# A change to a kernel

A Trainium2 kernel in raw Bass. Each change is traced through the code before it is run; then its result is given, and at the end why.

## The inputs

From the reference program:

~~~python
D_MODEL = 1024
BATCH = 1
SEQ = 128
DEPTH = 1
DEC_BATCH = 1
DEC_SEQ = 512
PAST_LEN = 128
GRID_W = 64
D_MIX = D_MODEL
GLA_HEADS = 4
GLA_WIDTH = D_MIX // 2
GLA_DV = GLA_WIDTH // GLA_HEADS
GLA_DK = GLA_DV // 2
GLA_LOWRANK = 16
GLA_GATE_NORM = 16.0
GLA_CHUNK = 64
SGU_WIDTH = D_MIX - GLA_WIDTH
SGU_GROUPS = 4
SGU_CH = SGU_WIDTH // SGU_GROUPS
SGU_CHUNK = 128
N_EXPERTS = 16
EC_CAPACITY_FACTOR = 2
D_EXPERT = 2048
EPS = 1e-6
QK_W = GLA_HEADS * GLA_DK
OFF_Q = 0
OFF_K = OFF_Q + QK_W
OFF_V = OFF_K + QK_W
OFF_G = OFF_V + GLA_WIDTH
OFF_AF = OFF_G + GLA_WIDTH
OFF_AB = OFF_AF + GLA_LOWRANK
OFF_U = OFF_AB + GLA_LOWRANK
OFF_SV = OFF_U + SGU_WIDTH
D_IN = OFF_SV + SGU_WIDTH
kernel_name = "hybrid_gla_sgu_ecmoe_diffusion_step"
_drawn_inputs = setup_inputs
def setup_inputs(seed: int = 0) -> dict:
    key = jax.random.key(seed)
    ks = jax.random.split(key, 32)
    f32 = jnp.float32
    nrm = lambda i, shape, s: jax.random.normal(ks[i], shape, f32) * s
    st_shape = (DEC_BATCH, DEPTH, GLA_HEADS, GLA_DK, GLA_DV)
    return {
        "x_prompt": nrm(0, (BATCH, SEQ, D_MODEL), 1.0),
        "x_sample": nrm(1, (DEC_BATCH, DEC_SEQ, D_MODEL), 1.0),
        "state_gla_fwd": nrm(2, st_shape, 0.5),
        "state_gla_bwd": nrm(3, st_shape, 0.5),
        "c": nrm(4, (DEC_BATCH, D_MODEL), 1.0),
        "c_ctx": nrm(5, (D_MODEL,), 1.0),
        "ada_w": nrm(6, (DEPTH, D_MODEL, 6 * D_MODEL), 0.5 * D_MODEL ** -0.5),
        "ada_b": nrm(7, (DEPTH, 6 * D_MODEL), 0.02),
        "norm1_w": 1.0 + nrm(8, (DEPTH, D_MODEL), 0.02),
        "w_in": nrm(9, (DEPTH, D_MODEL, D_IN), D_MODEL ** -0.5),
        "gla_wa2_f": nrm(10, (DEPTH, GLA_LOWRANK, QK_W), GLA_LOWRANK ** -0.5),
        "gla_ba_f": nrm(11, (DEPTH, QK_W), 0.1),
        "gla_wa2_b": nrm(12, (DEPTH, GLA_LOWRANK, QK_W), GLA_LOWRANK ** -0.5),
        "gla_ba_b": nrm(13, (DEPTH, QK_W), 0.1),
        "gla_norm_w": 1.0 + nrm(14, (DEPTH, GLA_DV), 0.02),
        "sgu_norm_w": 1.0 + nrm(15, (DEPTH, SGU_WIDTH), 0.02),
        "sgu_ws": nrm(16, (DEPTH, SGU_GROUPS, SGU_CHUNK, SGU_CHUNK), SGU_CHUNK ** -0.5),
        "sgu_bs": 1.0 + nrm(17, (DEPTH, SGU_GROUPS, SGU_CHUNK), 0.02),
        "w_out": nrm(18, (DEPTH, D_MIX, D_MODEL), D_MIX ** -0.5),
        "norm2_w": 1.0 + nrm(19, (DEPTH, D_MODEL), 0.02),
        "router_w": nrm(20, (DEPTH, D_MODEL, N_EXPERTS), D_MODEL ** -0.5),
        "exp_w1": nrm(21, (DEPTH, N_EXPERTS, D_MODEL, D_EXPERT), D_MODEL ** -0.5),
        "exp_w3": nrm(22, (DEPTH, N_EXPERTS, D_MODEL, D_EXPERT), D_MODEL ** -0.5),
        "exp_w2": nrm(23, (DEPTH, N_EXPERTS, D_EXPERT, D_MODEL), D_EXPERT ** -0.5),
        "final_norm_w": 1.0 + nrm(24, (D_MODEL,), 0.02),
    }
def setup_inputs(seed=0):
    import zlib
    import numpy as np
    out = dict(_drawn_inputs(seed))
    spreads = {}
    factors = {'state_gla_fwd': 8.0,
     'state_gla_bwd': 8.0,
     'gla_norm_w': 8.0,
     'sgu_norm_w': 8.0,
     'sgu_bs': 8.0,
     'norm2_w': 8.0,
     'final_norm_w': 2.873}
    for name, (base, spread) in spreads.items():
        noise = np.random.default_rng([zlib.crc32(name.encode()), seed]).standard_normal(out[name].shape)
        drawn = base * np.exp(spread * noise) if base else spread * noise
        out[name] = __import__('jax').numpy.asarray(drawn.astype(out[name].dtype))
    for name, factor in factors.items():
        out[name] = (out[name] * factor).astype(out[name].dtype)
    return out
~~~

## The kernel

This version passes the check below. Parts that the changes do not touch are left out, as marked.

~~~python
from contextlib import ExitStack
import numpy as np
import concourse.bass as bass
from concourse import mybir
ALU = mybir.AluOpType
ACT = mybir.ActivationFunctionType
F32 = mybir.dt.float32
I32 = mybir.dt.int32
U32 = mybir.dt.uint32
AX_X = mybir.AxisListType.X
P = 128
D = 1024
KT = D // P
SAMPLE, PROMPT = 512, 128
TILES = (SAMPLE + PROMPT) // P
ST = SAMPLE // P
TOK = SAMPLE + PROMPT
HEADS, DK, DV = 4, 64, 128
CH = 64
CHUNKS = TOK // CH
SCH = SAMPLE // CH
# ... lines 22 to 24 left out
EXPERTS = 16
FE = 2048
CAP_S, CAP_P = 2 * SAMPLE // EXPERTS, 2 * PROMPT // EXPERTS
SLOTS = CAP_S + CAP_P
# ... lines 29 to 31 left out
COL_QK, COL_V, COL_G, COL_A, COL_U, COL_SV = 0, 512, 1024, 1536, 1568, 2080
BANKS = 8
CHUNK_F = 4096
RING = 6
TRUNK_RING = 3
V_ADAB, V_C, V_CCTX, V_N1, V_N2, V_BS, V_BA, V_GLAW, V_ROWS = 0, 48, 56, 64, 72, 80, 84, 88, 89
SHIFT1, SCALE1, GATE1, SHIFT2, SCALE2, GATE2 = 0, 8, 16, 24, 32, 40
def shape_constants():
# ... lines 40 to 42 left out
    ident = np.eye(P, dtype=np.float32)
# ... lines 44 to 54 left out
def job_numbers():
# ... lines 56 to 63 left out
    names += [("kd", t) for t in range(TILES)] + [("ds", n) for n in range(CHUNKS)]
# ... lines 65 to 87 left out
            names += [("out", t - 2, 1)]
        if t >= 3:
            names += [("logit", t - 3)]
    names += [("pS",), ("pP",), ("slots",), ("X", 0), ("X", 1)]
# ... lines 92 to 98 stand in the diff
    b = ROLE_BANK[role]
    return TRUNK_IN_BANK[b] + ROLES[b].index(role) + 1 + expert * len(ROLES[b])
# ... lines 101 to 108 stand in the diff
                            ("in", COL_SV)] + ADA[8:12] + [("out", 0), ("out", 512)])
CHUNK_OF = {c: n for n, c in enumerate(TRUNK_CHUNKS)}
EXPERT_SLOT = [3, 4, 5, 1, 2, 0]
LOADS_BEFORE = [len([n for n in range(len(TRUNK_CHUNKS)) if n % TRUNK_RING == s]) if s < TRUNK_RING else 0
                for s in range(RING)]
EXPERT_LOADS = 12
def trunk_kernel(nc, x_prompt, x_sample, s0_f, s0_b, c, c_ctx, ada_w, ada_b, norm1_w, w_in, wa2_f, ba_f,
                 wa2_b, ba_b, gla_norm_w, sgu_norm_w, sgu_ws, sgu_bs, w_out, norm2_w, router_w, w1, w3, w2,
                 final_norm_w, table, pos_row, pos_col, y_prompt, y_sample, new_f, new_b):
    with ExitStack() as ctx:
        def sb(name, cols):
            return ctx.enter_context(nc.sbuf_tensor(name, [P, cols], F32))
        def sem(name):
            return ctx.enter_context(nc.semaphore(name))
        ring = sb("ring", RING * CHUNK_F)
        consts = sb("consts", 3 * P + TOK)
        ident = consts[:, 0:P]
# ... lines 126 to 129 left out
        silu_c = sb("silu_c", PART * KT)[:].rearrange("p (k w) -> p k w", w=PART)
# ... lines 131 to 135 left out
        x = sb("x", TILES * D)[:].rearrange("p (t d) -> p t d", t=TILES)
        feat = sb("feat", TILES * D)
# ... lines 138 to 143 left out
        up = TRUNK_RING * CHUNK_F
        q = ring[:, up:up + 2560].rearrange("p (h n) -> p h n", h=HEADS)
        k = ring[:, up + 2560:up + 5120].rearrange("p (h n) -> p h n", h=HEADS)
        v = ring[:, up + 5120:up + 7680].rearrange("p (t n) -> p t n", t=TILES)
# ... lines 148 to 151 left out
        both = sb("both", 15872)
# ... lines 153 to 177 left out
        top_val = both[0:EXPERTS, 10976:11072]
        top_rows = both[0:EXPERTS, 11072:11584].rearrange("p (i n) -> p i n", i=4)
        xe = both[:, 0:768].rearrange("p (k n) -> p k n", k=KT)
        xe_rows = both[0:SLOTS, 1536:2560]
        h_rows = both[:, 3584:5120].rearrange("p (r n) -> p r n", r=3)
        h = both[:, 5120:6656].rearrange("p (f n) -> p f n", f=FE // P)
        silu_h = both[:, 6656:7680].rearrange("p (b n) -> p b n", b=2)
        slot_tok = both[:, 7680:7696].bitcast(U32)
        slot_prob = both[:, 7712:7744].rearrange("p (i e) -> p i e", i=2)
        prob_now = both[:, 7744:7746]
        slot_out_p = both[:, 7746:7762].bitcast(U32)
        final_w = both[:, 8192:9216]
        last_rows = both[0:SLOTS, 9216:10240]
# ... lines 191 to 201 stand in the diff
        xn2_dram = nc.dram_tensor("xn2_dram", [TOK, D], F32, kind="Internal").ap()
        acc_dram = nc.dram_tensor("acc_dram", [TOK, D], F32, kind="Internal").ap()
        psum_filled = [sem(f"psum_filled{b}") for b in range(BANKS)]
        psum_stored = [sem(f"psum_stored{b}") for b in range(BANKS)]
        slot_loaded = [sem(f"slot_loaded{s}") for s in range(RING)]
        w13_read = sem("w13_read")
# ... lines 208 to 215 stand in the diff
        last_recip = sem("last_recip")
        last_rs = sem("last_rs")
        last_scaled = sem("last_scaled")
# ... lines 219 to 240 left out
        vec_expert_step = sem("vec_expert_step")
# ... lines 242 to 277 left out
        top_rows_ready = sem("top_rows_ready")
# ... lines 279 to 284 left out
        def bank(n):
            return psum[:, n % BANKS, :]
# ... lines 287 to 295 left out
        def stored(ins, n):
            ins.then_inc(psum_stored[n % BANKS], 1)
        def role_bank(role):
            return psum[:, ROLE_BANK[role], :]
        def wait_role_filled(eng, role, expert):
            eng.wait_ge(psum_filled[ROLE_BANK[role]], role_count(role, expert))
        def wait_role_stored(eng, role, expert):
            eng.wait_ge(psum_stored[ROLE_BANK[role]], role_count(role, expert))
        def wait_role_free(pe, role, expert):
            pe.wait_ge(psum_stored[ROLE_BANK[role]], role_count(role, expert) - 1)
        def role_filled(ins, role):
            ins.then_inc(psum_filled[ROLE_BANK[role]], 1)
        def role_stored(ins, role):
            ins.then_inc(psum_stored[ROLE_BANK[role]], 1)
# ... lines 310 to 314 left out
        def wait_expert_chunk(pe, m, expert):
            slot = EXPERT_SLOT[m % RING]
            pe.wait_ge(slot_loaded[slot], 16 * (LOADS_BEFORE[slot] + m // RING + 1) + expert * (16 * EXPERT_LOADS // RING))
            return chunk(slot)
        def wait_trunk_chunk_read(sp, n):
            name, col = TRUNK_CHUNKS[n]
            if name == "ada":
                wait_filled(sp, JOB["adaR", col // 512])
            elif name == "in":
                last = {COL_QK: ("qkP",), COL_V: ("v", TILES - 1), COL_G: ("g", TILES - 1),
                        COL_U: ("u", TILES - 1), COL_SV: ("sv", TILES - 1)}[col]
                wait_filled(sp, JOB[last])
            else:
                wait_filled(sp, JOB["out", TILES - 1, col // 512])
        def wait_expert_chunk_read(sp, m, expert):
            back, m = (1, m + EXPERT_LOADS) if m < 0 else (0, m)
            when = expert - back
            if m < 6:
                sp.wait_ge(w13_read, m + 1 + when * 6)
            elif m < 8:
                wait_role_filled(sp, ("R1_2", "R3_2")[m - 6], when)
# ... lines 336 to 342 stand in the diff
        in_k = w_in[0].rearrange("(k p) n -> p k n", p=P)
        out_k = w_out[0].rearrange("(k p) n -> p k n", p=P)
        vec_sources = [(V_C, c.rearrange("a (k n) -> (a k) n", n=P)), (V_CCTX, c_ctx.rearrange("(k n) -> k n", n=P)),
# ... lines 346 to 350 left out
        def _(sp):
            sp.dma_start(ident, table[:, 0:P]).then_inc(ident_loaded, 16)
            for row, src in vec_sources[:4]:
                sp.dma_start(vec_rows[row:row + src.shape[0], 0:src.shape[1]], src).then_inc(vecs_loaded, 16)
            for n, (name, col) in enumerate(TRUNK_CHUNKS):
                if n >= TRUNK_RING:
                    wait_trunk_chunk_read(sp, n - TRUNK_RING)
                src = {"ada": ada_k, "in": in_k, "out": out_k}[name][:, :, col:col + 512]
                sp.dma_start(chunk(n % TRUNK_RING).rearrange("p (k n) -> p k n", k=KT), src)\
                    .then_inc(slot_loaded[n % TRUNK_RING], 16)
                if n == 0:
                    for t in range(ST):
                        sp.dma_start(x[:, t, :], sample_x[:, t, :]).then_inc(x_loaded[t], 16)
                    sp.dma_start(x[:, ST, :], prompt_x).then_inc(x_loaded[ST], 16)
                if n == 4:
                    sp.dma_start(consts[:, P:], table[:, P:3 * P + TOK]).then_inc(consts_loaded, 16)
                if n == 11:
                    sp.wait_ge(qe_ready, 1)
                    sp.wait_ge(ke_ready, 1)
                    sp.dma_start(states[0:DK, 0, :, :], s0_f[0, 0].rearrange("h d e -> d h e"))\
                        .then_inc(s0_loaded, 16)
                    sp.dma_start(states[DK:P, SCH - 1, :, :], s0_b[0, 0].rearrange("h d e -> d h e"))\
                        .then_inc(s0_loaded, 16)
                if n == 16:
                    sp.wait_ge(fin_ready, 1)
                    sp.dma_start(new_f[0, 0].rearrange("h d e -> d h e"), fin[0:DK, :, :]).then_inc(state_saved, 16)
                    sp.dma_start(new_b[0, 0].rearrange("h d e -> d h e"), fin[DK:P, :, :]).then_inc(state_saved, 16)
            def load_expert_chunk(m, expert):
                slot = EXPERT_SLOT[m % RING]
                if m < 8:
                    which, k2 = EXPERT_CHUNKS[m]
# ... lines 382 to 388 stand in the diff
            sp.wait_ge(o_ready, TILES)
            for m in range(RING):
                if m >= 3:
                    wait_trunk_chunk_read(sp, {3: 16, 4: 17, 5: 18}[m])
                load_expert_chunk(m, 0)
            for m in range(RING, EXPERT_LOADS):
                wait_expert_chunk_read(sp, m - RING, 0)
                load_expert_chunk(m, 0)
            with sp.Fori(1, LAST) as expert:
                for m in range(EXPERT_LOADS):
                    wait_expert_chunk_read(sp, m - RING, expert)
                    load_expert_chunk(m, expert)
            for m in range(EXPERT_LOADS):
                if m == 9:
                    sp.wait_ge(acc_saved, 16 * (TILES + LAST))
                    for t in OUT_ORDER:
                        sp.dma_start(x[:, t, :], acc_dram[t * P:(t + 1) * P, :]).then_inc(acc_loaded[t], 16)
                wait_expert_chunk_read(sp, m - RING, LAST)
                load_expert_chunk(m, LAST)
            for i, t in enumerate(OUT_ORDER):
                sp.wait_ge(y_ready, i + 1)
                dst = (y_sample.rearrange("b (t p) d -> p (b t) d", p=P)[:, t, :] if t < ST
                       else y_prompt.rearrange("b p d -> p (b d)"))
                sp.dma_start(dst, y_out[:, t, :]).then_inc(y_saved, 16)
            sp.wait_ge(y_saved, 16 * TILES)
            sp.wait_ge(state_saved, 32)
            sp.wait_ge(last_saved, 32)
        @block.gpsimd
        def _(pool):
            nc.gpsimd.memset(silu_c, 0.0).then_inc(silu_c_zeroed, 1)
            rows = pos_row.rearrange("(t h) n -> h t n", h=2)
            for half in range(2):
                pool.dma_start(pos_r[64 * half:64 * half + 64, :, :], rows[half:half + 1].to_broadcast([64, ST, 512]))\
# ... lines 422 to 426 left out
            for gr in range(4):
                lo = gr * PART
                pool.dma_start(a_up[lo:lo + LOWRANK, :, 0:DK], wa2_f[0].rearrange("r (h n) -> r h n", n=DK)).then_inc(wa_loaded, 16)
                pool.dma_start(a_up[lo + LOWRANK:lo + 2 * LOWRANK, :, DK:P], wa2_b[0].rearrange("r (h n) -> r h n", n=DK))\
# ... lines 431 to 439 left out
            def gather(expert):
                pool.indirect_dma_start(out=xe_rows, out_offset=None, in_=xn2_dram,
                                        in_offset=bass.IndirectOffsetOnAxis(ap=slot_tok[0:SLOTS, expert:expert + 1], axis=0))\
                    .then_inc(gathered, 16)
            wait_filled(pool, JOB["slots",])
            nc.gpsimd.memset(xe[:, :, SLOTS:PADDED], 0.0).then_inc(xe_zeroed, 1)
            pool.dma_start(final_w, final_norm_w.rearrange("(a n) -> a n", a=1).to_broadcast([P, D])).then_inc(final_loaded, 16)
# ... lines 447 to 450 left out
            gather(1)
            for expert in range(LAST):
                if expert + 2 < EXPERTS:
# ... lines 454 to 460 stand in the diff
            pool.wait_ge(acc_saved, 16 * (TILES + LAST))
            pool.indirect_dma_start(out=last_rows, out_offset=None, in_=acc_dram,
                                    in_offset=bass.IndirectOffsetOnAxis(ap=slot_tok[0:SLOTS, LAST:EXPERTS], axis=0))\
# ... lines 464 to 466 left out
            pool.indirect_dma_start(out=y_sample.rearrange("b n d -> (b n) d"),
                                    out_offset=bass.IndirectOffsetOnAxis(ap=slot_tok[0:CAP_S, LAST:EXPERTS], axis=0),
                                    in_=last_out[0:CAP_S, :], in_offset=None).then_inc(last_saved, 16)
            pool.wait_ge(last_moved, 1)
            pool.indirect_dma_start(out=y_prompt.rearrange("b n d -> (b n) d"),
                                    out_offset=bass.IndirectOffsetOnAxis(ap=slot_out_p[0:CAP_P, LAST:EXPERTS], axis=0),
                                    in_=last_out_p, in_offset=None).then_inc(last_saved, 16)
        @block.tensor
        def _(pe):
            def ada_product(c5):
# ... lines 477 to 479 left out
                for i in range(2):
                    for gr in range(4):
                        kt = 4 * i + gr
                        mm = nc.tensor.matmul(bank(n)[gr * PART:(gr + 1) * PART, :], silu_c[:, kt, :], w[:, kt, :],
                                              start=(i == 0), stop=(i == 1))
                filled(mm, n)
            def ada_turn(c5):
# ... lines 487 to 489 left out
                for j in range(4):
                    mm = nc.tensor.transpose(bank(n)[:, j * P:(j + 1) * P], ada_rows[:, c5 % 2, j * P:(j + 1) * P], ident)
# ... lines 492 to 589 left out
            for t in range(TILES):
# ... lines 591 to 595 left out
                for hd in range(HEADS):
                    for half, n in enumerate(jobs):
                        rows = slice(half * CH, (half + 1) * CH)
# ... lines 599 to 655 left out
            def mix_turn(t):
                pe.wait_ge(o_ready, t + 1)
                pe.wait_ge(s_ready, TILES)
                for half in range(2):
                    n = JOB["mT", t, half]
                    wait_bank_free(pe, n)
                    src = o_tok[:, t % 2, :] if half == 0 else s[:, t, :]
# ... lines 663 to 730 left out
            for t in range(ST):
                mm = nc.tensor.transpose(bank(n)[0:EXPERTS, t * P:(t + 1) * P], probs[:, t, 0:EXPERTS], ident)
# ... lines 733 to 735 left out
            filled(nc.tensor.transpose(bank(n)[0:EXPERTS, 0:P], probs[:, ST, 0:EXPERTS], ident), n)
            pe.wait_ge(top_rows_ready, 1)
            n = JOB["slots",]
            wait_bank_free(pe, n)
            for i in range(4):
                mm = nc.tensor.transpose(bank(n)[:, i * EXPERTS:(i + 1) * EXPERTS], top_rows[:, i, :], ident[0:EXPERTS, 0:EXPERTS])
            filled(mm, n)
            def turn_xe(out, half):
                for j in range(4):
                    kt = 4 * half + j
                    mm = nc.tensor.transpose(out[:, j * SLOTS:(j + 1) * SLOTS], xe_rows[:, kt * P:(kt + 1) * P], ident[0:SLOTS, 0:SLOTS])
# ... lines 747 to 750 left out
                wait_bank_free(pe, n)
                filled(turn_xe(bank(n), half), n)
            pe.wait_ge(xe_zeroed, 1)
# ... lines 754 to 834 stand in the diff
            with pe.Fori(0, LAST) as expert:
                expert_products(expert)
            expert_products(LAST, last=True)
        @block.scalar
        def _(act):
# ... lines 840 to 844 left out
            for row, src in vec_sources[4:]:
                act.dma_start(vec_rows[row:row + src.shape[0], 0:src.shape[1]], src).then_inc(vecs_loaded, 16)
# ... lines 847 to 853 left out
            stored(nc.scalar.copy(wsT, bank(n).rearrange("p (g n) -> p g n", g=GROUPS)), n)
            def store_ada_rows(first, end):
                for c5 in range(first, end):
# ... lines 857 to 860 left out
                    stored(nc.scalar.copy(ada_rows[:, c5 % 2, :], bank(n)), n)
# ... lines 862 to 883 left out
            for m in range(5):
                n = JOB["qkS", m] if m < 4 else JOB["qkP",]
                wait_filled(act, n)
                for mm in ([m] if m < 4 else range(4)):
                    dst, scale = (q, DK ** -0.5) if mm < 2 else (k, 1.0)
                    for hh in range(2):
                        for half in range(2):
                            src = bank(n)[hh * DK:(hh + 1) * DK, :] if m < 4 else bank(n)[hh * DK:(hh + 1) * DK, mm * P:(mm + 1) * P]
                            hd = 2 * (mm % 2) + hh
                            lo, hi = (0, SAMPLE) if m < 4 else (SAMPLE, TOK)
# ... lines 894 to 926 left out
            for ck in range(CHUNKS):
                n = JOB["ds", ck]
                wait_filled(act, n)
                src = bank(n).rearrange("p (h e) -> p h e", h=HEADS)
                if ck < SCH:
                    moves = [(slice(0, DK), ck + 1)] * (ck + 1 < SCH) + [(slice(DK, P), ck - 1)] * (ck > 0)
# ... lines 933 to 945 left out
            for t in range(TILES):
                n = JOB["sv", t]
                wait_filled(act, n)
                stored(nc.scalar.activation(s_vn(t), bank(n), ACT.Gelu_apprx_tanh), n)
# ... lines 950 to 952 left out
            def mix_store(t):
# ... lines 954 to 959 left out
                stored(nc.scalar.activation(mixT[:, t % 2, 0:4, :], bank(n).rearrange("p (k n) -> p k n", k=4), ACT.Identity,
# ... lines 961 to 963 left out
                stored(nc.scalar.copy(mixT[:, t % 2, 4:8, :], bank(n).rearrange("p (k n) -> p k n", k=4)), n)
# ... lines 965 to 969 left out
            for t in range(TILES + 3):
                if 1 <= t <= TILES:
# ... lines 972 to 975 left out
                    stored(nc.scalar.copy(o_tok[:, (t - 1) % 2, :], bank(n)), n)
                    act.wait_ge(o_recip, t)
                    nc.scalar.activation(stats[:, 108:112], stats[:, 104:108], ACT.Sqrt).then_inc(o_rs, 1)
                    if t == 1:
                        for qd in range(4):
                            n = JOB["g1", qd]
                            wait_filled(act, n)
# ... lines 983 to 993 stand in the diff
                    if t > 3:
                        wait_filled(act, JOB["logit", t - 4])
                    stored(nc.scalar.copy(h2T[:, 0:4, :], bank(n).rearrange("p (k n) -> p k n", k=4)), n)
                if 2 <= t < TILES + 2:
                    norm2(t - 2)
# ... lines 999 to 1026 stand in the diff
            for i, t in enumerate(OUT_ORDER):
                act.wait_ge(acc_loaded[t], 16)
                nc.scalar.activation(y_out[:, t, :], x[:, t, :], ACT.Square, accum_out=stats[:, 130 + i:131 + i]).then_inc(y_squared, 1)
            act.wait_ge(y_recip, 1)
            nc.scalar.activation(stats[:, 140:140 + TILES], stats[:, 135:135 + TILES], ACT.Sqrt).then_inc(y_rs, 1)
            for half in range(2):
                act.wait_ge(last_half, half + 1)
                nc.scalar.activation(last_sq, last_rows[:, half * 512:half * 512 + 512], ACT.Square,
                                     accum_out=stats[0:SLOTS, 145 + half:146 + half]).then_inc(last_squared, 1)
                act.wait_ge(last_squared, half + 1)
            act.wait_ge(last_recip, 1)
            nc.scalar.activation(stats[0:SLOTS, 148:149], stats[0:SLOTS, 147:148], ACT.Sqrt).then_inc(last_rs, 1)
            act.wait_ge(last_scaled, 1)
            nc.scalar.copy(last_out_p, last_out[CAP_S:SLOTS, :]).then_inc(last_moved, 1)
        @block.vector
        def _(dve):
# ... lines 1043 to 1047 left out
            def mean_recip(out, sums, width, then, own=link):
                own(nc.vector.tensor_scalar(out, sums, 1.0 / width, EPS, ALU.mult, ALU.add))
# ... lines 1050 to 1052 left out
            stored(nc.vector.tensor_copy(vecs[:, 0:V_ROWS], bank(n)[:, 0:V_ROWS]), n)
            dve.wait_ge(pos_loaded, 48)
            for t in range(ST):
                dve.wait_ge(x_loaded[t], 16)
                nc.vector.tensor_tensor(x[:, t, 0:512], x[:, t, 0:512], pos_r[:, t, :], ALU.add)
                nc.vector.tensor_tensor(x[:, t, 512:D], x[:, t, 512:D], pos_c, ALU.add).then_inc(x_pos_ready, 1)
# ... lines 1059 to 1061 left out
            mean_recip(stats[:, 5:10], stats[:, 0:5], D, x_recip)
            dve.wait_ge(x_rs, 1)
            for t in range(TILES):
                nc.vector.tensor_scalar(xn[:, t, :], x[:, t, :], stats[:, 10 + t:11 + t], None, ALU.mult).then_inc(xn_ready, 1)
            def store_mod(first, end):
                for c5 in range(first, end):
                    n = JOB["adaT", c5]
                    wait_filled(dve, n)
                    dst = mod[:, 4 * c5:4 * c5 + 4, :]
# ... lines 1071 to 1073 left out
                    nc.vector.tensor_tensor(dst, dst, vecs[:, V_ADAB + 4 * c5:V_ADAB + 4 * c5 + 4, None].to_broadcast([P, 4, 2]),
                                            ALU.add).then_inc(mod_summed, 1)
# ... lines 1076 to 1121 left out
            nc.vector.tensor_tensor(cum4[DK:P], cum4[DK:P], z4[DK:P], ALU.add).then_inc(cum_ready, 1)
# ... lines 1123 to 1128 left out
            nc.vector.tensor_tensor(q2, q2, z, ALU.mult).then_inc(qe_ready, 1)
            dve.wait_ge(exp_rem, 1)
            nc.vector.tensor_tensor(rem, k2, rem, ALU.mult).then_inc(kdT_ready, 1)
            dve.wait_ge(exp_neg, 1)
            dve.wait_ge(kdT_ready, 1)
            nc.vector.tensor_tensor(k2, k2, cum, ALU.mult).then_inc(ke_ready, 1)
# ... lines 1135 to 1141 left out
            for ck in range(CHUNKS):
                wait_stored(dve, JOB["ds", ck])
            def advance(rows, dst, src, ck):
                for hd in range(HEADS):
                    ins = nc.vector.scalar_tensor_tensor(dst[rows, hd, :], src[rows, hd, :], chunk_decay[rows, hd, ck:ck + 1],
# ... lines 1147 to 1167 left out
            for t in range(TILES):
# ... lines 1169 to 1172 left out
                for gr in range(GROUPS):
                    cols = slice(gr * P, (gr + 1) * P)
                    ins = nc.vector.scalar_tensor_tensor(s[:, t, cols], sgu_sq[:, cols], vecs[:, V_BS + gr:V_BS + gr + 1],
# ... lines 1176 to 1187 left out
            def head_norm(t):
# ... lines 1189 to 1196 left out
                nc.vector.tensor_tensor(ot, ot, g[:, t, :], ALU.mult).then_inc(o_ready, 1)
            def second_amps():
# ... lines 1199 to 1201 left out
                for w in range(2):
                    ins = nc.vector.tensor_tensor(router_amp[:, w], router, amp2[:, :, w:w + 1].to_broadcast([P, KT, EXPERTS]), ALU.mult)
                ins.then_inc(router_amp_ready, 1)
            def residual(t, half):
                w = 0 if t < ST else 1
                n = JOB["out", t, half]
                cols = slice(half * 512, (half + 1) * 512)
# ... lines 1209 to 1211 left out
                ins = nc.vector.tensor_tensor(x[:, t, cols], x[:, t, cols], out_tmp[:, half, :], ALU.add)
# ... lines 1213 to 1218 left out
                nc.vector.tensor_scalar(xn2[:, t, :], x[:, t, :], stats[:, 98:99], None, ALU.mult).then_inc(xn2_ready, 1)
# ... lines 1220 to 1230 left out
            for t in range(TILES + 3):
# ... lines 1232 to 1240 left out
                if t == 2:
                    for qd in range(4):
                        wait_stored(dve, JOB["g1", qd])
# ... lines 1244 to 1256 left out
            link(nc.vector.tensor_reduce(stats[:, 120:125], logits, AX_X, ALU.add))
            link(nc.vector.reciprocal(stats[:, 125:130], stats[:, 120:125]))
            nc.vector.tensor_tensor(probs[:, :, 0:EXPERTS], logits, stats[:, 125:130, None].to_broadcast([P, TILES, EXPERTS]), ALU.mult)\
                .then_inc(probs_ready, 1)
            link(nc.vector.memset(top_rows, 0.0))
            for name, lo, hi, first, rounds in (("pP", SAMPLE, TOK, CAP_S, CAP_P // 8), ("pS", 0, SAMPLE, 0, CAP_S // 8)):
                n = JOB[name,]
                wait_filled(dve, n)
                work = top_work[:, lo:hi]
                stored(nc.vector.tensor_copy(work, bank(n)[0:EXPERTS, 0:hi - lo]), n)
                wait_stored(dve, n)
                for r in range(rounds):
                    eight = slice(first + 8 * r, first + 8 * r + 8)
                    link(nc.vector.max(top_val[:, eight], work))
                    nc.vector.max_index(top_at[:, eight], top_val[:, eight], work)
                    link(nc.vector.match_replace(out=work, in_to_replace=top_val[:, eight], in_values=work, imm_value=-1.0))
# ... lines 1273 to 1281 stand in the diff
            nc.vector.tensor_copy(slot_out_p, bank(n)[:, 3 * EXPERTS:4 * EXPERTS])
            stored(nc.vector.tensor_copy(slot_prob, bank(n)[:, EXPERTS:3 * EXPERTS].rearrange("p (i e) -> p i e", i=2)), n)
            wait_stored(dve, n)
            xe_parts = ((slice(0, CAP_S), 0), (slice(CAP_S, SLOTS), 1))
            def modulate(src, half, own):
                kt = slice(4 * half, 4 * half + 4)
                src = src[:, 0:4 * SLOTS].rearrange("p (k n) -> p k n", k=4)
                for slots, w in xe_parts:
                    shape = [P, 4, slots.stop - slots.start]
                    ins = nc.vector.tensor_tensor(xe[:, kt, slots], src[:, :, slots], amp2[:, kt, w:w + 1].to_broadcast(shape), ALU.mult)
                own(ins)
                for slots, w in xe_parts:
                    shape = [P, 4, slots.stop - slots.start]
                    ins = nc.vector.tensor_tensor(xe[:, kt, slots], xe[:, kt, slots],
                                                  mod[:, SHIFT2 + 4 * half:SHIFT2 + 4 * half + 4, w:w + 1].to_broadcast(shape), ALU.add)
                return ins
            for half in range(2):
                n = JOB["X", half]
                wait_filled(dve, n)
                stored(modulate(bank(n), half, link), n)
            final_steps = [0]
            def link_final(ins):
                final_steps[0] += 1
                ins.then_inc(vec_final_step, 1)
                dve.wait_ge(vec_final_step, final_steps[0])
            def scale_tiles():
                dve.wait_ge(y_squared, TILES)
                mean_recip(stats[:, 135:135 + TILES], stats[:, 130:130 + TILES], D, y_recip, link_final)
                dve.wait_ge(final_loaded, 16)
                dve.wait_ge(y_rs, 1)
                for i, t in enumerate(OUT_ORDER):
# ... lines 1313 to 1320 stand in the diff
                mean_recip(total, total, D, last_recip, link_final)
                dve.wait_ge(last_rs, 1)
                nc.vector.scalar_tensor_tensor(last_out, last_rows, stats[0:SLOTS, 148:149], final_w[0:SLOTS], ALU.mult, ALU.mult)\
                    .then_inc(last_scaled, 1)
            def expert_work(expert, last=False):
                expert_steps = [0]
                PER_EXPERT = 3
                def link_expert(ins):
                    expert_steps[0] += 1
# ... lines 1330 to 1339 stand in the diff
                    for half in range(2):
# ... lines 1341 to 1363 stand in the diff
            expert_work(LAST, last=True)
_INS = ["x_prompt", "x_sample", "state_gla_fwd", "state_gla_bwd", "c", "c_ctx", "ada_w", "ada_b", "norm1_w", "w_in",
        "gla_wa2_f", "gla_ba_f", "gla_wa2_b", "gla_ba_b", "gla_norm_w", "sgu_norm_w", "sgu_ws", "sgu_bs", "w_out",
        "norm2_w", "router_w", "exp_w1", "exp_w3", "exp_w2", "final_norm_w"]
_OUTS = [(1, PROMPT, D), (1, SAMPLE, D), (1, 1, HEADS, DK, DV), (1, 1, HEADS, DK, DV)]
def kernel(**inputs):
# ... lines 1370 to 1377 left out
    for name, a in named:
        arrays[f"in_{name}_dram"] = a
        args.append(nc.dram_tensor(f"in_{name}_dram", a.shape, _mybir.dt.from_np(a.dtype), kind="ExternalInput").ap())
    for i, shape in enumerate(_OUTS):
        args.append(nc.dram_tensor(f"out_{i}_dram", shape, F32, kind="ExternalOutput").ap())
# ... lines 1383 to 1385 left out
~~~

## The check

Each version is built for the chip and then run in the instruction-level simulator with its race detector on. The run must end, and the outputs must be finite and agree with the reference within bounds. A version can fail by a data race, a semaphore race, a deadlock, NaN or inf, wrong values, a read of memory that it has not written, or a refusal by the build. The simulator fills memory that was never written with NaN and refuses most reads of bytes that still belong to an earlier tile.

## Change 1, to the kernel above

~~~diff
--- before.py
+++ after.py
@@ -92,7 +92,7 @@
     return {name: n for n, name in enumerate(names)}
 JOB = job_numbers()
 JOBS_TRUNK = len(JOB)
-ROLES = [["R1_0", "T_2"], ["R3_0", "Y_0"], ["R1_1", "X_0"], ["R3_1", "Y_1"], ["R1_2", "X_1"], ["R3_2"], ["T_0"], ["T_1"]]
+ROLES = [["R1_0", "X_0"], ["R3_0", "X_1"], ["R1_1"], ["R3_1"], ["R1_2"], ["R3_2"], ["Y_A"], ["Y_B"]]
 ROLE_BANK = {role: b for b, roles in enumerate(ROLES) for role in roles}
 TRUNK_IN_BANK = [len(range(b, JOBS_TRUNK, BANKS)) for b in range(BANKS)]
 def role_count(role, expert):
@@ -101,8 +101,7 @@
 OUT_ORDER = [ST] + list(range(ST))
 PART = 32
 PADDED = 3 * PART
-ROUNDS = [[(0, 0), (0, 1), (0, 2), (1, 2)], [(1, 0), (1, 1), (2, 0), (2, 1)], [(3, 0), (3, 1), (3, 2), (2, 2)]]
-DOWN_0 = [(0, 0), (0, 1), (0, 2), (1, 2)]
+PARTS = 3
 EXPERT_CHUNKS = [(which, k2) for k2 in range(KT // 2) for which in range(2)]
 ADA = [("ada", 512 * c) for c in range(12)]
 TRUNK_CHUNKS = (ADA[0:4] + [("in", COL_QK), ADA[4], ("in", COL_V), ADA[5], ("in", COL_G), ADA[6], ("in", COL_U), ADA[7],
@@ -191,11 +190,11 @@
         last_out = both[0:SLOTS, 10240:11264]
         last_out_p = both[0:CAP_P, 11264:12288]
         last_sq = both[0:SLOTS, 12288:12800]
-        gate2_0 = both[:, 12800:13312]
-        gate2_1 = both[:, 13312:13824]
+        gate2_s = both[:, 12800:13312]
+        gate2_p = both[:, 13312:13824]
         y = both[0:PADDED, 13824:14848]
         y_out = feat[:].rearrange("p (t d) -> p t d", t=TILES)
-        y_odd = both[0:CAP_S, 14848:15360]
+        y_pair = both[0:2 * PART, 14848:15872].rearrange("p (i n) -> p i n", i=2)
         def s_vn(t):
             return both[:, 7680 + 512 * t:8192 + 512 * t]
         psum = ctx.enter_context(nc.psum_tensor("psum", [P, BANKS, 512], F32))
@@ -208,8 +207,8 @@
         w2_read = sem("w2_read")
         silu_c_zeroed = sem("silu_c_zeroed")
         xe_zeroed = sem("xe_zeroed")
+        h_turned = [sem(f"h_turned{part}") for part in range(PARTS)]
         mod_summed = sem("mod_summed")
-        y_added = sem("y_added")
         last_loaded = sem("last_loaded")
         last_half = sem("last_half")
         last_squared = sem("last_squared")
@@ -336,7 +335,7 @@
             elif m < 11:
                 sp.wait_ge(w2_read, m - 7 + when * 3)
             else:
-                wait_role_filled(sp, "Y_1", when)
+                wait_role_filled(sp, "Y_A", when)
         sample_x = x_sample.rearrange("b (t p) d -> p (b t) d", p=P)
         prompt_x = x_prompt.rearrange("b p d -> p (b d)")
         ada_k = ada_w[0].rearrange("(k p) n -> p k n", p=P)
@@ -382,7 +381,7 @@
                     src = (w1, w3)[which][0, bass.ds(expert, 1)].rearrange("a (k p) n -> p (a k) n", p=P)[:, 2 * k2:2 * k2 + 2, :]
                     dst = chunk(slot).rearrange("p (k n) -> p k n", k=2)
                 else:
-                    src = w2[0, bass.ds(expert, 1)].rearrange("a (k p) n -> p (a k) n", p=P)[:, (m - 8) * 4:(m - 8) * 4 + 4, :]
+                    src = w2[0, bass.ds(expert, 1)].rearrange("a (p k) n -> p (a k) n", p=P)[:, (m - 8) * 4:(m - 8) * 4 + 4, :]
                     dst = chunk(slot).rearrange("p (k n) -> p k n", k=4)
                 sp.dma_start(dst, src).then_inc(slot_loaded[slot], 16)
             wait_filled(sp, JOB["mT", TILES - 1, 1])
@@ -454,7 +453,7 @@
                     wait_role_filled(pool, "X_0", expert)
                     wait_role_filled(pool, "X_1", expert)
                     gather(expert + 2)
-                pool.wait_ge(y_added, expert + 1)
+                wait_role_stored(pool, "Y_A", expert)
                 pool.wait_ge(acc_saved, 16 * (TILES + expert))
                 pool.indirect_dma_start(out=acc_dram, out_offset=bass.IndirectOffsetOnAxis(ap=slot_tok[0:SLOTS, expert:expert + 1], axis=0),
                                         in_=y[0:SLOTS, :], in_offset=None, compute_op=ALU.add).then_inc(acc_saved, 16)
@@ -754,81 +753,70 @@
             for half in range(2):
                 wait_stored(pe, JOB["X", half])
             def expert_products(expert, last=False):
-                def up(which, r, kt, w):
-                    role = f"{('R1', 'R3')[which]}_{r}"
+                def up(which, part, kt, w):
+                    role = f"{('R1', 'R3')[which]}_{part}"
                     if kt == 0:
                         wait_role_free(pe, role, expert)
-                    for i, (f4, part) in enumerate(ROUNDS[r]):
-                        mm = nc.tensor.matmul(role_bank(role)[i * PART:(i + 1) * PART, :], xe[:, kt, part * PART:(part + 1) * PART],
+                    for f4 in range(4):
+                        mm = nc.tensor.matmul(role_bank(role)[f4 * PART:(f4 + 1) * PART, :], xe[:, kt, part * PART:(part + 1) * PART],
                                               w[:, kt % 2, f4 * 512:(f4 + 1) * 512], start=(kt == 0), stop=(kt == KT - 1))
                     if kt == KT - 1:
                         role_filled(mm, role)
                     return mm
                 def up_chunk(which, k2):
                     return wait_expert_chunk(pe, EXPERT_CHUNKS.index((which, k2)), expert).rearrange("p (k n) -> p k n", k=2)
-                def turn_h(r):
-                    role = f"T_{r}"
-                    wait_role_free(pe, role, expert)
-                    wait_role_stored(pe, f"R3_{r}", expert)
-                    for j in range(4):
-                        mm = nc.tensor.transpose(role_bank(role)[:, j * P:(j + 1) * P], h_rows[:, r, j * P:(j + 1) * P], ident)
-                    role_filled(mm, role)
-                def down(i):
-                    w = wait_expert_chunk(pe, 8 + i, expert).rearrange("p (k n) -> p k n", k=4)
+                def down_sample(i, w):
                     for f in range(4):
-                        ft = 4 * i + f
-                        at = 0
-                        for half, part in DOWN_0:
-                            m0 = nc.tensor.matmul(role_bank("Y_0")[at:at + PART, :], h[:, ft, part * PART:(part + 1) * PART],
-                                                  w[:, f, half * 512:(half + 1) * 512], start=(ft == 0), stop=(ft == 15))
-                            at += PART
-                    if i == 3:
-                        role_filled(m0, "Y_0")
+                        c = 4 * i + f
+                        for half in range(2):
+                            for part in range(2):
+                                at = (2 * half + part) * PART
+                                mm = nc.tensor.matmul(role_bank("Y_A")[at:at + PART, :], h[:, c, part * PART:(part + 1) * PART],
+                                                      w[:, f, half * 512:(half + 1) * 512], start=(c == 0), stop=(c == 15))
+                    return mm
+                def down_prompt(i, w):
                     for f in range(0, 4, 2):
                         for odd in range(2):
-                            ft = 4 * i + f + odd
-                            for part in range(CAP_S // PART):
-                                at = odd * CAP_S + part * PART
-                                m1 = nc.tensor.matmul(role_bank("Y_1")[at:at + PART, :], h[:, ft, part * PART:(part + 1) * PART],
-                                                      w[:, f + odd, 512:D], start=(ft < 2), stop=(ft >= 14))
-                    if i == 3:
-                        role_filled(m1, "Y_1")
-                    else:
-                        m1.then_inc(w2_read, 1)
+                            c = 4 * i + f + odd
+                            for half in range(2):
+                                at = (2 * odd + half) * PART
+                                mm = nc.tensor.matmul(role_bank("Y_B")[at:at + PART, :], h[:, c, 2 * PART:PADDED],
+                                                      w[:, f + odd, half * 512:(half + 1) * 512], start=(c < 2), stop=(c >= 14))
+                    return mm
+                def down_chunk(i):
+                    return wait_expert_chunk(pe, 8 + i, expert).rearrange("p (k n) -> p k n", k=4)
                 for k2 in range(KT // 2 - 1):
                     for which in range(2):
                         w = up_chunk(which, k2)
                         for kt in (2 * k2, 2 * k2 + 1):
-                            for r in range(3):
+                            for r in range(PARTS):
                                 mm = up(which, r, kt, w)
                         mm.then_inc(w13_read, 1)
-                ends = []
                 for which in range(2):
-                    ends.append(up_chunk(which, KT // 2 - 1))
-                    for r in range(3):
-                        up(which, r, KT - 2, ends[which])
-                for r in range(2):
-                    for which in range(2):
-                        up(which, r, KT - 1, ends[which])
-                turn_h(0)
-                for which in range(2):
-                    up(which, 2, KT - 1, ends[which])
-                turn_h(1)
-                wait_role_free(pe, "Y_0", expert)
-                wait_role_free(pe, "Y_1", expert)
-                wait_role_stored(pe, "T_0", expert)
-                down(0)
-                turn_h(2)
+                    w = up_chunk(which, KT // 2 - 1)
+                    for part in range(PARTS):
+                        for kt in (KT - 2, KT - 1):
+                            up(which, part, kt, w)
                 if not last:
                     pe.wait_ge(gathered, 32 + expert * 16)
                     for half in range(2):
                         wait_role_free(pe, f"X_{half}", expert)
                         role_filled(turn_xe(role_bank(f"X_{half}"), half), f"X_{half}")
-                wait_role_stored(pe, "T_1", expert)
-                down(1)
-                wait_role_stored(pe, "T_2", expert)
-                down(2)
-                down(3)
+                wait_role_free(pe, "Y_A", expert)
+                wait_role_free(pe, "Y_B", expert)
+                for part in range(PARTS - 1):
+                    pe.wait_ge(h_turned[part], expert + 1)
+                for i in range(4):
+                    w = down_chunk(i)
+                    if i < 3:
+                        down_sample(i, w)
+                    if i == 0:
+                        pe.wait_ge(h_turned[PARTS - 1], expert + 1)
+                    mm = down_prompt(i, w)
+                    if i < 3:
+                        mm.then_inc(w2_read, 1)
+                role_filled(mm, "Y_B")
+                role_filled(down_sample(3, w), "Y_A")
                 if not last:
                     for half in range(2):
                         wait_role_stored(pe, f"X_{half}", expert)
@@ -983,11 +971,14 @@
                             stored(nc.scalar.copy(gate1_rows[:, qd // 2, (qd % 2) * 512:(qd % 2) * 512 + 512], bank(n)), n)
                     mix_store(t - 1)
                 if t == TILES + 2:
-                    for qd, dst, rows in ((0, gate2_0, slice(0, CAP_S)), (1, gate2_1, slice(0, P)),
-                                          (2, gate2_0, slice(CAP_S, CAP_S + PART)), (3, gate2_0, slice(CAP_S + PART, P))):
+                    for qd, dst in ((0, gate2_s), (1, gate2_s), (2, gate2_p), (3, gate2_p)):
                         n = JOB["g2", qd]
                         wait_filled(act, n)
-                        stored(nc.scalar.copy(dst[rows], bank(n)[rows]), n)
+                        half = qd % 2
+                        strips = [slice(CAP_S * half, CAP_S * (half + 1))] if qd < 2 else [slice(PART * at, PART * (at + 1)) for at in (half, half + 2)]
+                        for rows in strips:
+                            ins = nc.scalar.copy(dst[rows], bank(n)[rows])
+                        stored(ins, n)
                 if t >= 3:
                     n = JOB["hT", t - 3, 0]
                     wait_filled(act, n)
@@ -999,28 +990,14 @@
             act.wait_ge(max_ready, 1)
             nc.scalar.activation(logits, logits, ACT.Exp).then_inc(exp_ready, 1)
             def expert_work(expert):
-                def store_h(r):
-                    role = f"T_{r}"
-                    wait_role_filled(act, role, expert)
-                    src = role_bank(role).rearrange("p (j n) -> p j n", j=4)
-                    moves = [[(0, 0, 0, PADDED), (PADDED, 1, 2 * PART, PART)],
-                             [(0, 1, 0, 2 * PART), (2 * PART, 2, 0, 2 * PART)],
-                             [(0, 3, 0, PADDED), (PADDED, 2, 2 * PART, PART)]][r]
-                    for lo, f4, to, width in moves:
-                        ins = nc.scalar.copy(h[:, 4 * f4:4 * f4 + 4, to:to + width], src[:, :, lo:lo + width])
-                    role_stored(ins, role)
                 def silu(r):
                     role = f"R1_{r}"
                     wait_role_filled(act, role, expert)
                     if r == 2:
                         wait_role_stored(act, "R3_0", expert)
                     role_stored(nc.scalar.activation(silu_h[:, r % 2, :], role_bank(role), ACT.Silu), role)
-                silu(0)
-                silu(1)
-                store_h(0)
-                silu(2)
-                store_h(1)
-                store_h(2)
+                for part in range(PARTS):
+                    silu(part)
             with act.Fori(0, LAST) as expert:
                 expert_work(expert)
             expert_work(LAST)
@@ -1273,9 +1250,11 @@
             nc.vector.tensor_copy(top_rows[:, 0, 0:CAP_S], top_at[:, 0:CAP_S])
             nc.vector.tensor_scalar(top_rows[:, 0, CAP_S:SLOTS], top_at[:, CAP_S:SLOTS], float(SAMPLE), None, ALU.add)
             nc.vector.tensor_copy(top_rows[:, 3, 0:CAP_P], top_at[:, CAP_S:SLOTS])
-            nc.vector.tensor_copy(top_rows[:, 1, 0:SLOTS], top_val[:, 0:SLOTS])
-            nc.vector.tensor_copy(top_rows[:, 1, PADDED:PADDED + CAP_P], top_val[:, CAP_S:SLOTS])
-            nc.vector.tensor_copy(top_rows[:, 2, CAP_S:P], top_val[:, 0:CAP_S]).then_inc(top_rows_ready, 1)
+            for at in range(2):
+                nc.vector.tensor_copy(top_rows[:, 1, at * CAP_S:(at + 1) * CAP_S], top_val[:, 0:CAP_S])
+            for at in range(3):
+                nc.vector.tensor_copy(top_rows[:, 2, at * PART:at * PART + CAP_P], top_val[:, CAP_S:SLOTS])
+            nc.vector.tensor_copy(top_rows[:, 2, PADDED:PADDED + CAP_P], top_val[:, CAP_S:SLOTS]).then_inc(top_rows_ready, 1)
             n = JOB["slots",]
             wait_filled(dve, n)
             nc.vector.tensor_copy(slot_tok, bank(n)[:, 0:EXPERTS]).then_inc(slots_ready, 1)
@@ -1313,8 +1292,7 @@
                     nc.vector.scalar_tensor_tensor(y_out[:, t, :], x[:, t, :], stats[:, 140 + i:141 + i], final_w, ALU.mult, ALU.mult)\
                         .then_inc(y_ready, 1)
             def add_last():
-                link_final(nc.vector.tensor_tensor(y[0:CAP_S, 512:D], y[0:CAP_S, 512:D], y_odd, ALU.add))
-                nc.vector.tensor_tensor(last_rows[:, 512:D], last_rows[:, 512:D], y[0:SLOTS, 512:D], ALU.add).then_inc(last_half, 1)
+                nc.vector.tensor_tensor(last_rows[0:CAP_S, 512:D], last_rows[0:CAP_S, 512:D], y[0:CAP_S, 512:D], ALU.add).then_inc(last_half, 1)
                 dve.wait_ge(last_squared, 2)
                 total = stats[0:SLOTS, 147:148]
                 link_final(nc.vector.tensor_tensor(total, stats[0:SLOTS, 145:146], stats[0:SLOTS, 146:147], ALU.add))
@@ -1330,10 +1308,15 @@
                     ins.then_inc(vec_expert_step, 1)
                     dve.wait_ge(vec_expert_step, expert_steps[0] + expert * PER_EXPERT)
                 link_expert(nc.vector.tensor_copy(prob_now, slot_prob[:, :, bass.ds(expert, 1)].rearrange("p i e -> p (i e)")))
-                for r in range(3):
-                    wait_role_stored(dve, f"R1_{r}", expert)
-                    wait_role_filled(dve, f"R3_{r}", expert)
-                    role_stored(nc.vector.tensor_tensor(h_rows[:, r, :], silu_h[:, r % 2, :], role_bank(f"R3_{r}"), ALU.mult), f"R3_{r}")
+                for part in range(PARTS):
+                    wait_role_stored(dve, f"R1_{part}", expert)
+                    wait_role_filled(dve, f"R3_{part}", expert)
+                    role_stored(nc.vector.tensor_tensor(h_rows[:, part, :].rearrange("p (c a) -> p a c", a=PART),
+                                                        silu_h[:, part % 2, :].rearrange("p (a c) -> p a c", a=PART),
+                                                        role_bank(f"R3_{part}").rearrange("p (a c) -> p a c", a=PART), ALU.mult), f"R3_{part}")
+                    wait_role_stored(dve, f"R3_{part}", expert)
+                    nc.vector.transpose(h[:, :, part * PART:(part + 1) * PART], h_rows[:, part, :].rearrange("p (c a) -> p c a", a=PART))\
+                        .then_inc(h_turned[part], 1)
                 if last:
                     scale_tiles()
                 else:
@@ -1341,23 +1324,32 @@
                         wait_role_filled(dve, f"X_{half}", expert)
                         role_stored(modulate(role_bank(f"X_{half}"), half, link_expert), f"X_{half}")
                 dve.wait_ge(acc_saved, 16 * TILES + expert * 16)
-                wait_role_filled(dve, "Y_0", expert)
-                y0, y1 = role_bank("Y_0"), role_bank("Y_1")
-                nc.vector.scalar_tensor_tensor(y[0:PADDED, 0:512], y0[0:PADDED], prob_now[0:PADDED, 0:1], gate2_0[0:PADDED], ALU.mult, ALU.mult)
-                role_stored(nc.vector.scalar_tensor_tensor(y[CAP_S:PADDED, 512:D], y0[PADDED:P], prob_now[PADDED:P, 0:1], gate2_0[PADDED:P],
-                                                           ALU.mult, ALU.mult), "Y_0")
+                wait_role_filled(dve, "Y_B", expert)
+                y_a, y_b = role_bank("Y_A"), role_bank("Y_B")
+                for odd in range(2):
+                    rows = slice(2 * PART * odd, 2 * PART * (odd + 1))
+                    ins = nc.vector.scalar_tensor_tensor(y_pair[:, odd, :], y_b[rows], prob_now[rows, 1:2], gate2_p[rows], ALU.mult, ALU.mult)
+                role_stored(ins, "Y_B")
+                wait_role_stored(dve, "Y_B", expert)
+                for half in range(2):
+                    rows, cols = slice(PART * half, PART * (half + 1)), slice(512 * half, 512 * (half + 1))
+                    ins = nc.vector.tensor_tensor(y[CAP_S:PADDED, cols], y_pair[rows, 0, :], y_pair[rows, 1, :], ALU.add)
                 if last:
-                    wait_role_stored(dve, "Y_0", expert)
+                    link_final(ins)
                     dve.wait_ge(last_loaded, 16)
-                    nc.vector.tensor_tensor(last_rows[:, 0:512], last_rows[:, 0:512], y[0:SLOTS, 0:512], ALU.add).then_inc(last_half, 1)
-                wait_role_filled(dve, "Y_1", expert)
-                nc.vector.scalar_tensor_tensor(y[0:CAP_S, 512:D], y1[0:CAP_S], prob_now[0:CAP_S, 0:1], gate2_1[0:CAP_S], ALU.mult, ALU.mult)
-                role_stored(nc.vector.scalar_tensor_tensor(y_odd, y1[CAP_S:P], prob_now[CAP_S:P, 1:2], gate2_1[CAP_S:P], ALU.mult, ALU.mult), "Y_1")
-                wait_role_stored(dve, "Y_1", expert)
+                    nc.vector.tensor_tensor(last_rows[CAP_S:SLOTS], last_rows[CAP_S:SLOTS], y[CAP_S:SLOTS], ALU.add)
+                wait_role_filled(dve, "Y_A", expert)
+                for half in range(2):
+                    rows, cols = slice(CAP_S * half, CAP_S * (half + 1)), slice(512 * half, 512 * (half + 1))
+                    ins = nc.vector.scalar_tensor_tensor(y[0:CAP_S, cols], y_a[rows], prob_now[rows, 0:1], gate2_s[rows], ALU.mult, ALU.mult)
+                    if half == 0 and last:
+                        link_final(ins)
+                        nc.vector.tensor_tensor(last_rows[0:CAP_S, 0:512], last_rows[0:CAP_S, 0:512], y[0:CAP_S, 0:512], ALU.add)\
+                            .then_inc(last_half, 1)
+                role_stored(ins, "Y_A")
                 if last:
+                    wait_role_stored(dve, "Y_A", expert)
                     add_last()
-                else:
-                    nc.vector.tensor_tensor(y[0:CAP_S, 512:D], y[0:CAP_S, 512:D], y_odd, ALU.add).then_inc(y_added, 1)
                 assert last or expert_steps[0] == PER_EXPERT
             with dve.Fori(0, LAST) as expert:
                 expert_work(expert)
~~~

### Trace

1. The hunks, in order.
- `ROLES`: banks 0 and 1 hold R1_0/X_0 and R3_0/X_1; banks 2 to 5 one role each; Y_A bank 6, Y_B bank 7; the T roles go.
- `ROUNDS` and `DOWN_0` give way to `PARTS = 3`.
- `gate2_s`, `gate2_p` renamed; `y_pair` takes `both[0:64, 14848:15872]`.
- Semaphores `h_turned[0..2]` added, `y_added` removed.
- SP: chunk 11's slot waits on Y_A filled; `w2` rows become `(p k)`.
- Pool: the scatter waits on Y_A stored.
- PE: new `up` layout, no `turn_h`, new `down_sample` and `down_prompt`.
- ACT: new gate2 copies; `store_h` removed.
- DVE: new `top_rows` fills, permuted `h_rows` write, `nc.vector.transpose` into `h`, new Y evacuation, changed `add_last`.

2. Layout of `h`. Bank `R1_part`, partition 32·f4+s, column n holds slot s, feature 512·f4+n. The product writes `h_rows[p, c*32+a]` from column `a*16+c` (a of 32, c of 16). The Trainium skill, "VectorE: DVE Perf Modes", states that this transpose works on independent 32×32 blocks. So `h[32*f4+a, c, 32*part+s]` is feature 512·f4+16·a+c = 16·p+c with p = 32·f4+a. `"a (p k) n -> p (a k) n"` with k = 16 gives row 16·p+k, and chunk i holds k = 4i..4i+3, matching `c = 4 * i + f`. For p = 33, c = 5: f4 = 1, a = 1, feature 512+16+5 = 533 = 16·33+5. The operands are fp32 SBUF, 128 partitions, inner run 32, shapes [128,16,32] on both sides. Whether the builder takes a three-dimensional strided output is not printed; the Trainium skill does not say.

3. PSUM groups. Y_A: four groups at `at` 0, 32, 64, 96, each `start=(c == 0)`. Y_B: `at = (2*odd+half)*32`; c = 0 starts quadrants 0 and 1, c = 1 starts 2 and 3, c = 14 and 15 stop them. The Trainium skill, "PSUM — Partial Sum Buffer", says groups in different quadrants of one bank are independent. Each quadrant gets one start per expert, and all matmuls contract 128 rows, so no two row tiles share a bank.

4. Role counts, T = `TRUNK_IN_BANK[b]`. Bank 0: R1_0 is T+1+2e, X_0 is T+2+2e; PE fills them in that order, ACT stores the first, DVE the second. At e = 15, R1_0 free needs T+30 = X_0 of e = 14. X_0 free needs T+1+2e, the silu. X_1 free needs the R3_0 product, which waits for R1_0 stored and R3_0 filled, both roles filled earlier by PE. Single-role banks count T+1+e.

5. Can the ring deadlock? `w13_read` gets 3·2 = 6 per expert and `w2_read` 3, as the SP waits expect. Chunk 11 needs `w13_read` 6+6e, before the down products. Next expert's loads 0 and 1 wait R1_2 and R3_2 filled; part 2 is last in each `which` loop, so these cover all readers of chunks 6 and 7. `w2_read` rides on `down_prompt(i)`, after `down_sample(i)`; matmuls complete in program order. Y_A filled is chunk 11's last reader. PE's Y free waits need DVE's stores of e−1, which need `acc_saved` ≥ 80+16(e−1), from Pool's scatter e−2. For e = 0, `acc_saved` ≥ 80 comes from lines left out. No cycle forms.

6. `h_rows`, `h`, `silu_h`.
- The transpose follows `wait_role_stored(dve, R3_part)`; PE reads `h` after `h_turned[part]` ≥ e+1. `down_sample(0)` needs parts 0 and 1, `down_prompt(0)` waits part 2.
- Overwriting `h` at e+1 follows R3 filled of e+1, later on PE than every down matmul of e.
- Overwriting `h_rows` at e+1: the transpose of e → `h_turned` → PE → R3 filled e+1.
- `silu(0)` at e+1 overwrites `silu_h[:,0]`, last read by the R3_2 product of e. The removed `store_h` carried that order. Now: product → DVE's stored wait → transpose → `h_turned[2]` → PE → R1_0 filled e+1 → ACT. Slot 1 closes alike through `h_turned[1]`; `silu(2)` keeps its R3_0 wait.

7. Values. `prob_now[:,0]` comes from `top_rows[:,1]`: sample probabilities at 0:64 and 64:128, matching Y_A (half 0 then half 1). `prob_now[:,1]` has the 16 prompt probabilities at 0, 32, 64, 96, zero elsewhere by the linked memset. `gate2_s` rows 0:64 from qd 0, 64:128 from qd 1. `gate2_p` strips 0 and 2 from qd 2, 1 and 3 from qd 3, matching `2*odd+half`. All 128 rows of both are written. The old code read these jobs at the same meaning (qd 1 on all rows, qd 2 and 3 on upper rows); the `g2` producer is left out. One `stored` per job remains. `y_pair` ends at column 15872, the exact width.

8. Operand legality. `scalar_tensor_tensor` on Y_B: SBUF scalar and `gate2_p` both start at 0 or 64. The pair add: both inputs start at 32·half, 32 partitions, output at 64. The `last_rows[64:80]` add has both inputs at 64. No instruction has two PSUM inputs.

9. `y` and the scatter. The pair adds into `y[64:96]` carry no semaphore when not last. Pool waits for Y_A stored, on the second Y_A instruction, later in DVE's FIFO queue; the old `y_added` covered an unsignalled write into `y[0:64, 512:D]`... that one was behind a stored wait, so it is no exact parallel. The order here is a completion increment on a later instruction of a strict-FIFO engine, with a further instruction between. Rewrites of `y` follow `acc_saved` ≥ 80+16e. `y_pair` is read after `wait_role_stored(dve, "Y_B")`; its rewrite at e+1 follows `acc_saved`, hence scatter e, hence Y_A stored, which is behind the pair adds.

10. Bank 6 and 7 on DVE: Y_B reads follow Y_B filled while PE writes Y_A, another bank. `role_stored(ins, "Y_A")` sits on the second read, so PE's next start follows both.

11. Last expert. `link_final(ins)` covers the pair adds before `last_rows[64:80] += y[64:80]`, all columns, unsignalled. The half-0 instruction is linked, and waiting on it also places the prompt add before. Then `last_rows[0:64, 0:512]` increments `last_half` to 1; ACT squares rows 0:80, columns 0:512. Half 1 is `ins` for Y_A stored, one increment only. `add_last` follows the stored wait and raises `last_half` to 2. It writes columns 512:D while ACT reads 0:512, disjoint. `link_final` counts itself in trace order. `link_expert` stays at 1+2 = 3.

12. Weighing. Indices, counts and orders close. The riskiest new access is the three-dimensional `nc.vector.transpose` into `h`, closed for order by `wait_role_stored(dve, f"R3_{part}", expert)` and `h_turned`; a builder refusal stays possible. Next is Pool's read of `y[64:80]`, closed by `wait_role_stored(pool, "Y_A", expert)`. The forecast is a pass.

Verdict before the run: it passes the check (chance of passing: 77 in 100).

### Result

The version failed with a data race.

~~~text
RaceCondition: Single-core race (core 0)
WRITE(both) without proper synchronization with prior op READ(both) which is DVE instruction #353, but this WRITE is only synchronized with DVE instructions through #350.
Prior Instruction I-3387 : DVE TensorScalarPtr wait:S[psum_filled6]>=R[DVE_tmp_3343] out=[dt.float32@both_set+13824:[[15872, 64], [1, 512]]] in=[dt.float32@psum_set+3072:[[4096, 64], [1, 512]], dt.float32@both_set+7744:[[15872, 64], [1, 1]], dt.float32@both_set+12800:[[15872, 64], [1, 512]]] op0=AluOpType.mult reverse0=False op1=AluOpType.mult reverse1=False apply_transpose=False is_tensor_scalar_addr=False is_scalar_tensor_tensor=True is_tensor_tensor_scan=False negate_second_output=False 
Current Instruction I-3322 : DVE TensorCopy out=[dt.float32@both_set+7744:[[15872, 128], [1, 2]]] in=[dt.float32@both_set:R[DVE_tmp_3327][[15872, 128], [16, 2]]]  update:S[vec_expert_step]++1
~~~

## Trying a fix

The current instruction, I-3322, is the copy into `prob_now` (column 7744) that opens `expert_work`. The prior one, I-3387, DVE #353, is the half-0 `scalar_tensor_tensor` of bank 6: it writes `y[0:CAP_S, 0:512]` and reads `prob_now[rows, 0:1]`. In the loop, DVE's last wait on itself is for Y_B stored, which covers its work through #350, the second `y_pair` product. The pair adds are #351 and #352, and the two Y_A reads #353 and #354. Change 1 waits for Y_A stored only under `if last:`, so the next expert's copy can overwrite `prob_now` under both Y_A reads. The old code waited for Y_1 stored on every expert. A repair has to order both reads before the copy; the Y_A increment, on the second read, does so without changing a count.

~~~diff
--- before.py
+++ after.py
@@ -1348,6 +1348,6 @@
                             .then_inc(last_half, 1)
                 role_stored(ins, "Y_A")
+                wait_role_stored(dve, "Y_A", expert)
                 if last:
-                    wait_role_stored(dve, "Y_A", expert)
                     add_last()
                 assert last or expert_steps[0] == PER_EXPERT
~~~

DVE now waits on every expert for the increment of its own second Y_A read, #354, which also covers #353 and the pair adds, before `prob_now` is rewritten. The wait needs no other engine once those reads are issued, so it adds no cycle, and it adds no increment, so `PER_EXPERT` stays 3. The last expert is unchanged. What remains is a fault that the race hid, such as wrong values from the transpose or the left-out gate producer. Chance of passing: 88 in 100.

The patched version passed the check.

The run confirms that the awaited Y_A increment closes the reported pair and that no further fault shows in the check; the patched version was not run on a chip. The patch cures the fault and keeps all of change 1. It gives up only the overlap of the next expert's `prob_now` copy with the Y_A reads. The same wait, for the previous expert, could stand just before that copy.

## Why change 1 failed

The deciding rule comes from the message: a write can need to be synchronized with an earlier read even on the same engine, and for this DVE pair queue order alone does not count. Before the change, the unconditional `wait_role_stored(dve, "Y_1", expert)` protected the copy.

Harm on a chip is not settled. The Trainium skill, "VectorE: DVE Perf Modes", measures stale data for a same-engine read after a write; this pair is a write after a read.

The trace in hindsight. No step visited the rewrite of `prob_now` across the loop's back edge. Step 7 checked only its values: "`prob_now[:,0]` comes from `top_rows[:,1]`". Step 9 did the cross-trip check for `y` and `y_pair`, but not for the scalar that the same instructions read. Step 6 listed the order lost with `store_h`; step 9 recalled the old stored wait without asking what else it ordered. Setting the removed wait and its replacement under `if last:` beside the first instruction of `expert_work` would have shown the unordered pair. Step 12's "Indices, counts and orders close" was therefore false, and so was its forecast of a pass.

Step 9's doubt over the unsignalled pair adds concerns lines that stand unchanged in the patched version, so the check accepts them; step 12's transpose also builds there.

To carry over. When a change removes, moves or makes conditional an engine's wait on its own completion in a loop body, list every buffer read or written after the instruction whose increment the last remaining self-wait awaits, pointer scalars included. Then check what orders those accesses before the conflicting accesses of the next trip on that engine, whether a self-wait or a chain through another engine.
